# A change to a kernel

A Trainium2 kernel in raw Bass. Each change is traced through the code before it is run; then its result is given, and at the end why.

## The inputs

From the reference program:

~~~python
D_MODEL = 1024
BATCH = 1
SEQ = 256
DEPTH = 1
D_CONV = D_MODEL // 2
D_POOL = D_MODEL // 2
D_SC = D_MODEL // 2
CONV_A_K = 31
SC_K = 3
POOL_WINDOWS = (2, 4, 8, 16)
N_POOL_GROUPS = len(POOL_WINDOWS)
POOL_GROUP_DIM = D_POOL // N_POOL_GROUPS
POOL_OUT_DIM = D_MODEL // N_POOL_GROUPS
MAX_WINDOW = max(POOL_WINDOWS)
N_BRANCH = 3
PROJ_SPLITS = (D_CONV, 2 * D_CONV, 2 * D_CONV + D_POOL, 2 * D_CONV + D_POOL + D_SC,
               2 * D_CONV + D_POOL + 2 * D_SC, 2 * D_CONV + D_POOL + 3 * D_SC)
D_IN_PROJ = 2 * D_CONV + D_POOL + 3 * D_SC + N_BRANCH * D_MODEL
N_MEM = 256
XATTN_HEADS = 4
XATTN_HEAD_DIM = D_MODEL // XATTN_HEADS
MOE_GROUPS = 4
EXPERTS_PER_GROUP = 4
N_EXPERTS = MOE_GROUPS * EXPERTS_PER_GROUP
EXPERT_TOP_K = 2
D_EXPERT = D_MODEL // 4
EPS = 1e-6
GRID_W = 64
ATT_HEADS = 8
ATT_KV_HEADS = 2
ATT_HEAD_DIM = 64
ATT_Q_DIM = ATT_HEADS * ATT_HEAD_DIM
ATT_KV_DIM = ATT_KV_HEADS * ATT_HEAD_DIM
ATT_BLOCK = 128
ROPE_THETA = 10000.0
X_HEADS = 4
def setup_inputs(seed=0):
    out = dict(first_inputs(seed))
    for name, value in second_inputs(seed + 1).items():
        if name != "x":
            out[name + "_2"] = value
    return out
def setup_inputs(seed=0):
    import zlib
    import numpy as np
    out = dict(_drawn_inputs(seed))
    spreads = {}
    factors = {'pool_scale': 3.448,
     'norm_x_g': 8.0,
     'norm_mem_g': 3.503,
     'b_rg': 28.109,
     'b_re': 22.265,
     'q_norm_g_2': 8.0,
     'k_norm_g_2': 6.54,
     'conv_b_2': 3.912,
     'hg_lb_2': 2.778,
     'hg_out_norm_g_2': 3.006}
    for name, (base, spread) in spreads.items():
        noise = np.random.default_rng([zlib.crc32(name.encode()), seed]).standard_normal(out[name].shape)
        drawn = base * np.exp(spread * noise) if base else spread * noise
        out[name] = jnp.asarray(drawn.astype(out[name].dtype))
    for name, factor in factors.items():
        out[name] = (out[name] * factor).astype(out[name].dtype)
    return out
~~~

## The kernel

This version passes the check below. Parts that the changes do not touch are left out, as marked.

~~~python
from contextlib import ExitStack
import numpy as np
import concourse.bass as bass
from concourse import mybir
ALU = mybir.AluOpType
ACT = mybir.ActivationFunctionType
F32 = mybir.dt.float32
F32R = mybir.dt.float32r
BF16 = mybir.dt.bfloat16
I32 = mybir.dt.int32
AX_X = mybir.AxisListType.X
P = 128
T = 256
TT = T // P
D = 1024
DK = D // P
EPS = 1e-6
HW = 1024
RAW = 6
SPLIT = 4
# ... lines 21 to 24 left out
ACC = 4
# ... lines 26 to 30 left out
FF = 2816
# ... lines 32 to 53 left out
C_FFN = C_XO2 + 4
# ... lines 55 to 138 left out
def build(nc, stream, xt_in, memt_in, mem2t_in, small_in, const_in, mask_in, router_in, moe_in, gain_in, out_rows):
    ctx = ExitStack()
    with ctx:
        def sb(name, shape, dt=F32):
            return ctx.enter_context(nc.sbuf_tensor(name, shape, dt))
        def sem(name):
            return ctx.enter_context(nc.semaphore(name))
        psum = ctx.enter_context(nc.psum_tensor("psum", [P, 8, 512], F32))
        raw = sb("raw", [P, RAW, HW])
        WEIGHTS_AT = -(-nc.sbuf_base // 32) * 32
        wh = sb("wh", [P, SPLIT, HW], F32R)
        wl = sb("wl", [P, SPLIT, HW], F32R)
# ... lines 151 to 156 left out
        vm = sb("vm", [P, TT, D])
# ... lines 158 to 174 left out
        token = sb("token", [P, 5, TT])
        WORK = 12800
        ACT_AT = 8192
# ... lines 178 to 194 left out
        turn_h, turn_l = (at(n, Y_AT + i * PAIR, [P, TT, D], F32R) for i, n in enumerate(("turn_h", "turn_l")))
# ... lines 196 to 198 left out
        act_h, act_l = (at(n, ACT_AT + i * 4 * T, [P, 2, 2, T], F32R) for i, n in enumerate(("act_h", "act_l")))
# ... lines 200 to 245 left out
        vm_flat = vm.rearrange("p t d -> p (t d)")
# ... lines 247 to 305 left out
        kb = r(HG, T)
        hgate = r(HG, T)
        v2 = r(TT, 512)
        assert r.at <= 9216, r.at
        G = HG * T
        f_at, k_at = (DK * T + HG * T * i for i in (1, 3))
        q_back, q_forward = (ypair[:, G * i:G * (i + 1)].rearrange("p (a b) -> p a b", a=HG) for i in range(2))
        xgf = ypair[:, 0:PAIR].rearrange("p (a b) -> p a b", a=DK)
        AT_flat = ypair[:, PAIR:2 * PAIR]
        AT = AT_flat.rearrange("p (h s t) -> p h s t", h=HG, s=TT)
        Kc = sq[:, 0:HG, :]
        def view(base, *dims):
            return bass.AP(base.tensor, base.offset, [base.ap[0], *([s, n] for s, n in dims)])
        def by_side(x, start, n, h):
            return view(x[:, start:start + 1], (2 * h, n // (2 * h)), (G + h, 2), (1, h))
        aqk = memn[:, 0, 0:5, :]
        av2_T = memn[:, 0, 5, :]
        kdup = memn[:, 0, 5:7, :]
        asq2 = sq[:, 0:5, :]
        aqn = sq[:, 0:5, :]
        rtmp = sq[:, 5:7, :]
        r = Region(0)
        upad2 = r(2, 4, T + 2)
# ... lines 329 to 334 stand in the diff
        s_gain = sem("mix_gain_loaded")
        s_x = [sem(f"x_loaded{m}") for m in range(4)]
        s_first = sem("first_half_chunk_loaded")
        s_mem = sem("mem_loaded")
        s_mem2 = sem("mem2_loaded")
        s_cst = sem("const_loaded")
        s_mask = sem("mask_loaded")
        s_rt = sem("router_loaded")
        landed = [sem(f"landed{i}") for i in range(RAW)]
        hi_ready = sem("hi_ready")
        low_ready = sem("low_ready")
        half_done = sem("half_done")
        router_split = sem("router_split")
        mem_hi = sem("mem_hi")
        mem_split = sem("mem_split")
        unit_free = sem("unit_free")
        act_free = sem("act_free")
        xn_made = sem("xn_made")
        xn_hi = sem("xn_hi")
        xn_ready = sem("xn_ready")
        cx_steps = sem("cx_steps")
        ones_set = sem("ones_set")
        zeroed = sem("zeroed")
        xg_ready = sem("xg_ready")
        x_new = sem("x_new")
        gain_loaded = sem("gain_loaded")
        x_rows = sem("x_rows")
        token_sq = sem("token_sq")
# ... lines 363 to 368 stand in the diff
        xg_made = sem("xg_made")
        xg_high = sem("xg_high")
        sq_ready = sem("sq_ready")
        sq_folded = sem("sq_folded")
        sq_added = sem("sq_added")
        stats_done = sem("stats_done")
        std_ready = sem("std_ready")
        rstd_ready = sem("rstd_ready")
        memn_ready = sem("memn_ready")
        agate_sig = sem("agate_sig")
        a_glu = sem("a_glu")
        conv_a = sem("conv_a_steps")
        pads_zero = sem("pads_zero")
        pool_steps = sem("pool_steps")
        p_ready = sem("pooled_ready")
        c_ready = sem("c_ready")
        c_high = sem("c_high")
        c_split = sem("c_split")
        ln_added = sem("ln_added")
        ln_mean = sem("ln_mean")
        ln_centered = sem("ln_centered")
        ln_sq = sem("ln_sq")
# ... lines 391 to 438 left out
        sum_done = sem("sum_done")
# ... lines 440 to 471 left out
        fact_ready = sem("fact_ready")
# ... lines 473 to 536 left out
        def _(sp):
            group_at = {}
            def load(c):
                if c in MOE_HALVES:
                    p, h = MOE_HALVES[c]
                    if p not in group_at:
                        sp.wait_ge(order_ready, 1)
                        group_at[p] = nc.values_load(
                            order_i[0:1, p:p + 1], engines=[mybir.EngineType.SP], min_val=0, max_val=3,
                            skip_runtime_bounds_check_because="it is a rank among four groups")
                    src = stream[bass.ds(group_at[p] * 24 + (2 * C_MOE + h), 1)].rearrange("a p w -> (a p) w")
                else:
                    src = stream[c]
                sp.dma_start(raw[:, c % RAW, :], src).then_inc(landed[c % RAW], 16)
            for m in range(2):
                q, w = slice(2 * m, 2 * m + 2), slice(HW // 2 * m, HW // 2 * (m + 1))
                sp.dma_start(xT[:, q, :], xt_in[:, q, :]).then_inc(s_x[m], 16)
                sp.dma_start(raw[:, 0, w], stream[0][:, w]).then_inc((s_first, landed[0])[m], 16)
            for c in range(1, RAW):
                load(c)
            for c in range(RAW, HALVES):
                b = c - RAW
                if b in NATIVE:
                    sp.wait_ge(half_done, b + 1)
                else:
                    sp.wait_ge(low_ready, split_count(b))
                load(c)
# ... lines 564 to 570 stand in the diff
        def _(pe):
            units = UnitCount()
            def matmul(out, w, x, start, stop, **kw):
                return nc.tensor.matmul(out, w, x, start=start, stop=stop, **kw)
            def wait_raw(c):
                pe.wait_ge(landed[c % RAW], 16 * (c // RAW + 1))
            def wait_split(c):
                pe.wait_ge(low_ready, split_count(c))
            def free_bank(u):
                if u >= UNITS:
                    before = u - UNITS
                    pe.wait_ge(act_free if before in ACT_UNITS else unit_free, act_count(before) if before in ACT_UNITS else freed(before + 1))
            def three(out, a_h, a_l, b_h, b_l, start, stop, **kw):
                matmul(out, a_h, b_h, start, False, **kw)
                matmul(out, a_h, b_l, False, False, **kw)
                return matmul(out, a_l, b_h, False, stop, **kw)
            def columns(out, slot, x):
                for k in range(DK):
                    w = slice(k * P, (k + 1) * P)
                    last = three(out, wh[:, slot, w], wl[:, slot, w], x[0][:, k, :], x[1][:, k, :], k == 0, k == DK - 1)
                return last
            def project(n, x):
                u = units.take()
# ... lines 594 to 598 left out
            def project_rows(n, x):
                u = units.take()
                free_bank(u)
                for j in range(2):
                    c = 2 * n + j
                    wait_split(c)
                    for t in range(TT):
                        q = slice(t * P, (t + 1) * P)
                        for kk in range(DK // 2):
                            k = j * DK // 2 + kk
                            w = slice(kk * 256, (kk + 1) * 256)
                            last = three(psum[:, u % UNITS, t * 256:(t + 1) * 256], x[0][:, k, q], x[1][:, k, q],
                                         wh[:, SLOT[c], w], wl[:, SLOT[c], w], k == 0 and t == 0, k == DK - 1,
                                         skip_group_check=True)
                    last.then_inc(half_done, 1)
            def project_two(n, x, ready):
                u0 = units.take(2)
                free_bank(u0 + 1)
                for i, m, end in ((0, 0, 1), (1, 0, 1), (2, 0, 1), (0, 1, 2), (1, 1, 2), (2, 1, 2), (3, 0, 2),
# ... lines 618 to 621 left out
                    for k in range(2 * m, 2 * end):
                        if i == 0:
                            pe.wait_ge(xg_ready, DK * ready + k + 1)
                        w = slice(k * P, (k + 1) * P)
                        last = three(psum[:, (u0 + i // 2) % UNITS, (i % 2) * T:(i % 2 + 1) * T],
                                     wh[:, SLOT[c], w], wl[:, SLOT[c], w], x[0][:, k, :], x[1][:, k, :],
# ... lines 628 to 640 left out
            def native_two(n, u0):
                free_bank(u0 + 1)
                def product(i, k):
                    c = 2 * n + i
                    return matmul(psum[:, (u0 + i // 2) % UNITS, (i % 2) * T:(i % 2 + 1) * T],
                                  raw[:, c % RAW, k * P:(k + 1) * P], xgf[:, k, :],
                                  k == 0 and i % 2 == 0, k == DK - 1, skip_group_check=True)
                for k in range(2):
                    pe.wait_ge(xg_made, DK + k + 1)
                    for i in range(4):
                        if k == 0:
                            wait_raw(2 * n + i)
                        product(i, k)
                for i in range(4):
                    for k in (2, 3):
                        if i == 0:
                            pe.wait_ge(xg_made, DK + k + 1)
                        product(i, k)
                for i in range(4):
# ... lines 660 to 662 left out
                    for k in range(4, DK):
                        if i == 0:
                            pe.wait_ge(xg_made, DK + k + 1)
                        last = product(i, k)
                    last.then_inc(half_done, 1)
            def project_mix_two(n):
                u0 = units.take(2)
                free_bank(u0 + 1)
                def product(i, ks, start=False, stop=False):
                    c = 2 * n + i
                    for k in ks:
                        w = slice(k * P, (k + 1) * P)
                        last = three(psum[:, (u0 + i // 2) % UNITS, (i % 2) * T:(i % 2 + 1) * T],
                                     wh[:, SLOT[c], w], wl[:, SLOT[c], w], yh[:, k, :], yl[:, k, :],
                                     start and k == ks[0] and i % 2 == 0, stop and k == ks[-1], skip_group_check=True)
                    return last
                pe.wait_ge(mix_split, 1)
                for i in range(4):
                    wait_split(2 * n + i)
                    product(i, (0, 1), start=True)
                pe.wait_ge(rec_ready, 1)
                for i in range(4):
                    product(i, (4, 5))
                for i in range(4):
                    if i == 0:
                        pe.wait_ge(rec_ready, 2)
                    product(i, (6, 7))
                    if i == 0:
                        pe.wait_ge(mix_split, 2)
                    product(i, (2, 3), stop=True).then_inc(half_done, 1)
            def two_units(n, x, u0, wait_tile=None):
                def part(m, end=None):
# ... lines 695 to 697 left out
                    for i in range(4):
# ... lines 699 to 701 left out
                        for k in range(2 * m, 2 * end):
                            if wait_tile and i == 0:
                                wait_tile(k)
                            w = slice(k * P, (k + 1) * P)
                            last = three(psum[:, (u0 + i // 2) % UNITS, (i % 2) * T:(i % 2 + 1) * T],
                                         wh[:, SLOT[c], w], wl[:, SLOT[c], w], x[0][:, k, :], x[1][:, k, :],
# ... lines 708 to 725 left out
            def clear_sums(banks):
                pe.wait_ge(zeroed, 2)
                for b in banks:
                    matmul(psum[:, ACC + b, :], zeros[:], zeros[:, 0:1].to_broadcast([P, 512]), True, True)
# ... lines 730 to 805 left out
            def cross_values(h, pslot, bank):
                for d in range(2):
                    for m in range(TT):
                        last = matmul(psum[:, bank, d * T:(d + 1) * T], vm[:, m, h * 256 + d * P:h * 256 + (d + 1) * P],
# ... lines 810 to 890 left out
            for m in range(4):
                for i, (high, low, ready) in enumerate(((cy_h, cy_l, c_split), (ay_h, ay_l, a_split))):
# ... lines 893 to 897 left out
                    for j in range(2):
                        for k in range(4):
                            w = slice(k * 256 + j * P, k * 256 + (j + 1) * P)
                            last = three(psum[:, u % UNITS, j * T:(j + 1) * T], wh[:, SLOT[c], w], wl[:, SLOT[c], w],
# ... lines 902 to 952 left out
            def turn_x(t):
                q = slice(t * P, (t + 1) * P)
# ... lines 955 to 1017 left out
            def up_and_gate(n):
                p, _ = EXPERT_ORDER[n]
                for h in range(4):
# ... lines 1021 to 1024 left out
                    for q, w in enumerate(windows(p), FIRST_PASS[n]):
# ... lines 1026 to 1029 left out
                        for kk in range(2):
                            k = 2 * h + kk
                            col = slice(kk * 512, (kk + 1) * 512)
                            last = three(psum[:, 6 + q % 2, :], slots[:, 0, k, w * P:(w + 1) * P],
                                         slots[:, 1, k, w * P:(w + 1) * P], wh[:, SLOT[c], col], wl[:, SLOT[c], col],
# ... lines 1035 to 1042 left out
            def expert_down(n, fs):
# ... lines 1044 to 1048 left out
                for f in fs:
                    c = down_half(n) + f
                    wait_split(c)
                    for i, q in enumerate(range(FIRST_PASS[n], FIRST_PASS[n + 1])):
                        pe.wait_ge(hid_split, q + 1)
                        for h in range(2):
                            col = slice(h * 512, (h + 1) * 512)
                            last = three(psum[:, (2 * i if p == 3 else 4) + h, :], hid_h[:, q % 4, f, :], hid_l[:, q % 4, f, :],
                                         wh[:, SLOT[c], col], wl[:, SLOT[c], col],
                                         j == 0 and f == 0 and p != 1, j == 3 and f == 1 and p != 0)
                    last.then_inc(half_done, 1)
            def scatter(w):
                pe.wait_ge(y_split, max(w + 1, 2))
                for o in range(DK):
                    out = psum[:, ACC + o // 2, (o % 2) * T:(o % 2 + 1) * T]
# ... lines 1064 to 1066 left out
                    if w == 3 and o % 2:
                        last.then_inc(sum_done, 1)
# ... lines 1069 to 1088 left out
            def steps(first_chunk, count, per_pass):
                u0 = units.n
                def product(a, t, k, tok, w, c, half):
                    return matmul(psum[:, ACC + 2 * tok + half, :], a[:, t % 2, k, tok * P:(tok + 1) * P],
                                  w[:, SLOT[c], half * 512:(half + 1) * 512], False, False, skip_group_check=True)
                def down(c0, t, i):
                    pe.wait_ge(fact_high, i * 2 + (t + 1))
                    for k in range(2):
                        pe.wait_ge(hi_ready, i * per_pass + split_count(c0 + k))
                        for tok in range(TT):
                            for half in range(2):
                                product(act_h, t, k, tok, wh, c0 + k, half)
                    pe.wait_ge(fact_ready, i * 2 + (t + 1))
                    for k in range(2):
                        for tok in range(TT):
                            for half in range(2):
                                product(act_l, t, k, tok, wh, c0 + k, half)
                    for k in range(2):
                        pe.wait_ge(low_ready, i * per_pass + split_count(c0 + k))
                        for tok in range(TT):
                            for half in range(2):
                                last = product(act_h, t, k, tok, wl, c0 + k, half)
                        last.then_inc(half_done, 1)
# ... lines 1112 to 1131 stand in the diff
                    for t in range(TT):
                        for k in range(DK):
                            last = nc.tensor.transpose(psum[:, 2 * t + k // 4, (k % 4) * P:(k % 4 + 1) * P],
                                                       xT[:, k, t * P:(t + 1) * P], ident)
                        last.then_inc(x_rows, 1)
                def step(t, i):
                    c0 = 2 * (first_chunk + 2 + 3 * t)
                    for q in range(2):
                        u = u0 + 2 * t + q
                        pe.wait_ge(unit_free, i * UNITS + freed(U_FFN) + u - UNITS + 1 - U_FFN + q)
                        for j in range(2):
                            c = c0 + 2 * q + j
                            pe.wait_ge(low_ready, i * per_pass + split_count(c))
                            columns(psum[:, u % UNITS, j * T:(j + 1) * T], SLOT[c], xg).then_inc(half_done, 1)
                    down(c0 + 4, t, i)
                passes = (count - 1) // 2
                with pe.Fori(0, passes) as i:
                    step(0, i)
                    step(1, i)
                for t in range(2 * passes, count - 1):
                    step(t, 0)
                units.take(2 * (count - 1))
# ... lines 1154 to 1193 left out
            for j0 in (4, 0, 2):
                u = units.take()
                free_bank(u)
                for j in range(j0, min(j0 + 2, 5)):
                    for half in range(2):
                        last = matmul(psum[64 * half:64 * (half + 1), u % UNITS, (j - j0) * T:(j - j0 + 1) * T],
                                      head_row(10, 2 * j + half, 64), cden[0:10, 1, :], True, True)
# ... lines 1201 to 1334 left out
        def _(act):
            def fn(out, in_, f, **kw):
                return nc.scalar.activation(out, in_, f, **kw)
# ... lines 1338 to 1344 left out
            def square_part(k, m, src, ready=None, base=0):
                if k and m == 0:
                    act.wait_ge(stats_done, k)
                if ready is not None:
                    act.wait_ge(ready, base + m + 1)
                fn(sq[:, 2 * m:2 * m + 2, :], src[:, 2 * m:2 * m + 2, :], ACT.Square).then_inc(sq_ready, 1)
            def root(k, columns=False):
# ... lines 1352 to 1354 left out
                if columns:
                    fn(cols[:, 0, :], psum[:, STAT, T:T + TT], ACT.Sqrt, scale=1.0 / D, bias=eps[:])
                fn(std[:], psum[:, stat_bank(k), 0:T], ACT.Sqrt, scale=1.0 / D, bias=eps[:]).then_inc(std_ready, 1)
            def root_columns(k):
                act.wait_ge(stats_done, k + 1)
                fn(cols[:, 0, :], psum[:, STAT, T:T + TT], ACT.Sqrt, scale=1.0 / D, bias=eps[:]).then_inc(cols_root, 1)
# ... lines 1361 to 1365 left out
            def take_scaled(y, m, bank, gain_name, done):
                for j in range(2):
                    last = fn(y[:, 2 * m + j, :], bank[:, j, :], ACT.Copy, scale=sm(gain_name, 2 * m + j))
# ... lines 1369 to 1376 left out
            def next_input(n, k, name, base):
                for m in range(4):
                    q = slice(2 * m, 2 * m + 2)
                    act.wait_ge(x_new, base + m + 1)
                    if m:
                        for c in (2 * m, 2 * m + 1):
                            fn(xgf[:, c, :], xT[:, c, :], ACT.Copy, scale=sm(name, c)).then_inc(xg_made, 1)
                    act.wait_ge(xg_made, DK * n + 2 * m + 2)
                    nc.scalar.copy(xh[:, q, :], xgf[:, q, :]).then_inc(xg_high, 1)
                    square_part(k, m, xT)
            def round_high(c, i):
                act.wait_ge(landed[c % RAW], i * PASS_LANDED + 16 * (c // RAW + 1))
                if SLOT_BEFORE[c] is not None:
                    act.wait_ge(half_done, i * PASS + (SLOT_BEFORE[c] + 1))
                nc.scalar.copy(wh[:, SLOT[c], :], raw[:, c % RAW, :]).then_inc(hi_ready, 1)
# ... lines 1392 to 1401 left out
            for m in range(4):
                act.wait_ge(xn_made, m + 1)
                nc.scalar.copy(xh[:, 2 * m:2 * m + 2, :], xn[:, 2 * m:2 * m + 2, :]).then_inc(xn_hi, 1)
# ... lines 1405 to 1412 left out
            def from_unit(n, u, out, f=ACT.Copy):
# ... lines 1414 to 1434 left out
            def split_memory(i, pair, parts=range(4)):
                act.wait_ge(memn_ready, i + 1)
                for m in parts:
                    q = slice(2 * m, 2 * m + 2)
                    nc.scalar.copy(pair[:, q, :], memn[:, i, q, :]).then_inc(mem_hi, 1)
# ... lines 1440 to 1447 left out
            nc.scalar.copy(cy_h[:], cy[:]).then_inc(c_high, 1)
            from_unit(C_V1, 28, vm[:, :, 0:256])
# ... lines 1450 to 1452 left out
            from_unit(C_V1 + 1, 29, vm[:, :, 256:512])
            act.wait_ge(ln_var, 1)
            fn(lnstd, psum[:, 5, 0:T], ACT.Sqrt, scale=1.0 / 512, bias=eps[:]).then_inc(ln_std, 1)
# ... lines 1456 to 1458 left out
            for c in range(4):
                fn(actT[:, c, :], aacc[:, c, :], ACT.Silu, scale=sm("ln_g", c), bias=sm("ln_b", c)).then_inc(a_act, 1)
            from_unit(C_V1 + 2, 30, vm[:, :, 512:768])
            act.wait_ge(a_act, 4)
            nc.scalar.copy(ay_h[:], actT).then_inc(a_high, 1)
            def divide(hh):
                act.wait_ge(rsum_ready, hh + 1)
                for t in range(TT):
                    last = fn(probs[:, hh % 4, t, :], probs[:, hh % 4, t, :], ACT.Copy, scale=rsum[:, hh, t:t + 1])
                last.then_inc(probs_ready, 1)
            def copy_turned(hh, u):
# ... lines 1470 to 1472 left out
                nc.scalar.copy(probsT[:, hh % 3], unit_view(u)).then_inc(copied, 1)
            def exp(hh, scale):
# ... lines 1475 to 1477 left out
                for t in range(TT):
                    last = fn(probs[:, hh % 4, t, :], psum[:, 4 + hh % SB, t * T:(t + 1) * T], ACT.Exp,
                              scale=scale, bias=negm[:, hh, t:t + 1], accum_out=ssum[:, hh, t:t + 1])
# ... lines 1481 to 1493 left out
            def exps(base, heads, scale, turn_units, start, end, meanwhile=None, between_copies=None):
                for h in range(start, end):
                    hh = base + h
                    exp(hh, scale)
# ... lines 1498 to 1515 left out
            from_unit(C_V1B, 43, vm[:, :, 768:1024])
# ... lines 1517 to 1534 left out
            fn(cols[:, 0, :], psum[:, STAT, T:T + TT], ACT.Sqrt, scale=1.0 / D, bias=eps[:]).then_inc(std_ready, 1)
            def turn_high(t):
                act.wait_ge(x_turned, t + 1)
                for h in range(2):
                    fn(turn_h[:, t, h * 512:(h + 1) * 512], psum[:, turn_bank(t) + h, :], ACT.Copy,
                       scale=cols[:, 1, t:t + 1]).then_inc(turn_hi, 1)
            def expert_silu(q):
                fn(sg[:, q % 2, :], psum[:, 6 + q % 2, 0:T], ACT.Silu).then_inc(silu_done, 1)
            def hidden_high(q):
                act.wait_ge(hid_turned, q + 1)
                nc.scalar.copy(hid_h[:, q % 4], psum[:, 6 + q % 2, 0:T].rearrange("p (f s) -> p f s", f=2)
                               ).then_inc(hid_hi, 1)
            def sum_high(p, n):
                act.wait_ge(half_done, down_half(n) + 2)
                for i, w in enumerate(windows(p)):
                    for h in range(2):
                        nc.scalar.copy(slots[:, 0, 4 * h:4 * h + 4, w * P:(w + 1) * P],
                                       psum[:, (2 * i if p == 3 else 4) + h, :].rearrange("p (o s) -> p o s", o=4)
                                       ).then_inc(y_hi, 1)
            def take_key(m):
                act.wait_ge(half_done, 2 * (C_K2 + m) + 2)
                nc.scalar.copy(kT[:, 2 * m:2 * m + 2, :], unit_view(U_K2 + m)).then_inc(act_free, 1)
            def take_first(i):
                act.wait_ge(gathered, i + 1)
                out, got = first_view(i)
                nc.scalar.copy(out, got).then_inc(gather_act, 1)
            def take_other(j):
                act.wait_ge(gathered, others_gathered(j))
                out, got = other_view(j)
                nc.scalar.copy(out, got).then_inc(gather_act, 1)
# ... lines 1565 to 1642 left out
            def forget_sigmoid(m, unit):
                act.wait_ge(unit_free, freed(unit + 1))
                f, k = ((ff, kf), (fb, kb))[m // 2]
                h = slice(2 * (m % 2), 2 * (m % 2) + 2)
                fn(k[:, h, :], f[:, h, :], ACT.Sigmoid, scale=-1.0)
                fn(f[:, h, :], f[:, h, :], ACT.Sigmoid).then_inc(f_sig, 1)
            act.wait_ge(qk_sum, 1)
            fn(cden[0:10, 0, :], psum[0:10, 4, 0:T], ACT.Sqrt, scale=1.0 / 64, bias=eps[0:10, :]).then_inc(qk_std, 1)
# ... lines 1651 to 1661 left out
            def take_fill(n):
                act.wait_ge(half_done, 2 * (C_FILL + n) + 2)
                out = kT[:, 2 * n + 2:2 * n + 4, :] if n < 3 else vm[:, :, 256 * (n - 1):256 * n]
                nc.scalar.copy(out, psum[:, STAT, :].rearrange("p (j t) -> p j t", j=2)).then_inc(fill_free, 1)
            heads = 4, QH, 1.0 / 8, turn_units(U_GQA, QH, 2, BETWEEN)
            rec_unit = heads[3][5] + 1
            def place_k(i):
                h = 2 ** (i - 1)
                for hp in range(2):
# ... lines 1671 to 1675 left out
                    nc.scalar.copy(dst, by_side(work, k_at + hp * 2 * T, 2 * T, h)).then_inc(k_placed, 1)
# ... lines 1677 to 1688 left out
            def between_copies():
                act.wait_ge(rec_sum, 1)
                fn(cden[0:4, 0, :], psum[0:4, (heads[3][6] + 1) % UNITS, 0:T], ACT.Sqrt, scale=1.0 / 128, bias=eps[0:4, :]
# ... lines 1692 to 1708 left out
            nc.scalar.copy(vm[:, :, 768:1024], unit_view(U_V2B)).then_inc(act_free, 1)
# ... lines 1710 to 1718 left out
            act.dma_start(gain_rows, gain_in).then_inc(gain_loaded, 16)
            high.upto(2 * C_FFN + 6)
            root(10)
            def ffn_centre(f, half, i):
                act.wait_ge(unit_free, i * 4 + freed(U_FFN + 2 * f + half + 1))
                for j in (2 * half, 2 * half + 1):
                    col = SMALL["ffn_w"] + 16 * f + 4 * j
                    fn(fconv[:, f % 2, j, :], upad2[:, f % 2, j, 1:T + 1], ACT.Identity,
                       scale=small[:, bass.ds(i * 32 + (col + 1), 1)],
                       bias=small[:, bass.ds(i * 32 + (col + 3), 1)]).then_inc(fcentre, 1)
            def ffn_silu(f, i):
                act.wait_ge(fconv_steps, i * 16 + (8 * f + 4))
                fn(fconv[:, f % 2, 0:2, :], fconv[:, f % 2, 0:2, :], ACT.Silu).then_inc(fsilu, 1)
            def ffn_rounds(first, i):
                for c in (first, first + 1):
                    if c < HALVES:
                        round_high(c, i)
            def ffn_step(t, i):
                c0 = 2 * (C_FFN + 2 + 3 * t)
                ffn_rounds(c0 + 4, i)
                ffn_centre(t + 1, 0, i)
                ffn_rounds(c0 + 6, i)
                ffn_centre(t + 1, 1, i)
                ffn_silu(t + 1, i)
                ffn_rounds(c0 + 8, i)
            high.upto(2 * C_FFN + 7)
            fn(spare[:, 2:3], eps[:], ACT.Silu)
            ffn_centre(0, 0, 0)
            ffn_centre(0, 1, 0)
            ffn_silu(0, 0)
# ... lines 1749 to 1754 stand in the diff
                    act.wait_ge(sum_done, 4 + m + 1)
                    fn(sq_flat[:, 512 * m:512 * (m + 1)], psum[:, ACC + m, :], ACT.Square,
                       accum_out=token[:, h, t:t + 1]).then_inc(token_sq, 1)
                act.wait_ge(token_sq, 2 * t + 2)
                act.wait_ge(token_bias, t + 1)
                fn(token[:, 3, t:t + 1], token[:, 1, t:t + 1], ACT.Sqrt, scale=1.0 / D,
                   bias=token[:, 2, t:t + 1]).then_inc(token_root, 1)
        @block.gpsimd
        def _(pool):
            nc.gpsimd.memset(ones, 1.0).then_inc(ones_set, 1)
            nc.gpsimd.memset(apad[:, :, 0:CONV_K - 1], 0.0)
            nc.gpsimd.memset(upad[:, :, 0:PADW], 0.0)
            nc.gpsimd.memset(cpad[:, :, 0:C_K - 1], 0.0).then_inc(pads_zero, 1)
            added = [0]
            def pair(k, m):
                pool.wait_ge(sq_ready, 4 * k + m + 1)
                nc.gpsimd.tensor_tensor(sq[:, 2 * m, :], sq[:, 2 * m, :], sq[:, 2 * m + 1, :], ALU.add).then_inc(sq_folded, 1)
            def fold(k):
                if len(sum_tiles(k)) > 2:
                    for m in range(len(sum_tiles(k))):
                        pair(k, m)
                    return
                n = 3 if k in BY_COLUMNS or len(sum_tiles(k)) > 1 else 4
                pool.wait_ge(sq_ready, 4 * k + 1)
                for m in range(1, n):
                    pool.wait_ge(sq_ready, 4 * k + m + 1)
                    nc.gpsimd.tensor_tensor(sq[:, 0:2, :], sq[:, 0:2, :], sq[:, 2 * m:2 * m + 2, :],
                                            ALU.add).then_inc(sq_added, 1)
                    added[0] += 1
                    pool.wait_ge(sq_added, added[0])
                nc.gpsimd.tensor_tensor(sq[:, 0, :], sq[:, 0, :], sq[:, 1, :], ALU.add).then_inc(sq_folded, 1)
                if len(sum_tiles(k)) > 1:
                    pair(k, 3)
            for k in range(1, 5):
                fold(k)
            steps = [0]
            def then(ins):
                ins.then_inc(gate_step, 1)
                steps[0] += 1
                pool.wait_ge(gate_step, steps[0])
            pool.wait_ge(groups_ready, 1)
            for t in range(TT):
                last = nc.gpsimd.tensor_tensor(lprod[:, t, :].rearrange("p (g e) -> p g e", g=4),
                                               lt[:, t, 4:20].rearrange("p (g e) -> p g e", g=4),
                                               ohg[:, t, :].unsqueeze(2).to_broadcast([P, 4, 4]), ALU.mult)
            then(last)
            then(nc.gpsimd.tensor_tensor(lprod[:, :, 0:8], lprod[:, :, 0:8], lprod[:, :, 8:16], ALU.add))
# ... lines 1802 to 1807 stand in the diff
            v = nc.vector
            upd = [0]
            links = [0]
            def link(ins):
                ins.then_inc(chain, 1)
                links[0] += 1
                dve.wait_ge(chain, links[0])
            def tt(out, a, b, op):
                return v.tensor_tensor(out, a, b, op)
            def subtract(c, i):
                dve.wait_ge(hi_ready, i * PASS + split_count(c))
                tt(wl[:, SLOT[c], :], raw[:, c % RAW, :], f32(wh[:, SLOT[c], :]), ALU.subtract).then_inc(low_ready, 1)
            rest = Splitter(subtract)
            def full(n):
                rest.upto(2 * n + 3)
                dve.wait_ge(half_done, 2 * n + 2)
            def after(n):
                rest.upto(2 * n + 1 + SPLIT)
            def evac_scaled(n, out, k, split_next=True):
                full(n)
                u = units.take()
                tt(out, unit_view(u), two(rstd[:, k % 4, :]), ALU.mult).then_inc(unit_free, 1)
                if split_next:
                    after(n)
            def recip(k):
                dve.wait_ge(std_ready, roots(k) + 1)
                v.reciprocal(rstd[:, k % 4, :], std[:]).then_inc(rstd_ready, 1)
            def gain(name, m, also=None):
                for k in (2 * m, 2 * m + 1):
                    last = v.tensor_scalar(xh[:, k, :], xT[:, k, :], sm(name, k), None, ALU.mult)
                    if k == 2 * m and also is not None:
# ... lines 1839 to 1844 left out
            def split(m, src, h, l, done, n):
                q = slice(2 * m, 2 * m + 2)
# ... lines 1847 to 1866 left out
            v.memset(eps[:], EPS).then_inc(zeroed, 1)
# ... lines 1868 to 1880 left out
            for m in range(4):
                q = slice(2 * m, 2 * m + 2)
                tt(xn[:, q, :], xg32[:, q, :], two(rstd[:, 0, :]), ALU.mult).then_inc(xn_made, 1)
            rest.upto(4)
            for m in range(4):
                q = slice(2 * m, 2 * m + 2)
# ... lines 1887 to 1954 left out
            for n in range(4, 24):
                if n in (8, 9):
                    full(C_WIN + n)
                    h = slice(2 * (n - 8), 2 * (n - 8) + 2)
# ... lines 1959 to 1978 left out
            def split_memory(i, h, l, parts=range(4)):
                for m in parts:
                    q = slice(2 * m, 2 * m + 2)
# ... lines 1982 to 1995 left out
            for m in range(2):
                h = slice(2 * m, 2 * m + 2)
# ... lines 1998 to 2005 left out
            link(v.reciprocal(lnrstd, lnstd))
            for m in range(2):
                h = slice(2 * m, 2 * m + 2)
# ... lines 2009 to 2025 left out
            for m in range(4):
                full(C_MERGE + m)
                uc, ua = units.take(), units.take()
                q = slice(2 * m, 2 * m + 2)
# ... lines 2030 to 2045 left out
            v_dst = lambda m: vm[:, :, 256 * m:256 * (m + 1)]
# ... lines 2047 to 2051 left out
            def attention(base, heads, group, scale, take_out, between=None, ahead=None):
                def row_max(h):
# ... lines 2054 to 2058 left out
                    v.tensor_scalar(negm[:, hh, :], nmax[:, hh, :], -scale, None, ALU.mult).then_inc(neg_ready, 1)
                def invert(h):
                    hh = base + h
                    dve.wait_ge(exp_done, hh + 1)
                    v.reciprocal(rsum[:, hh, :], ssum[:, hh, :]).then_inc(rsum_ready, 1)
# ... lines 2064 to 2096 left out
            def cross_out(h, u):
                q = slice(2 * h, 2 * h + 2)
# ... lines 2099 to 2112 left out
            link(v.reciprocal(lbt[:, 5, :], lbt[:, 5, :]))
# ... lines 2114 to 2125 left out
            v.reciprocal(cols[:, 1, :], cols[:, 0, :]).then_inc(rstd_ready, 1)
# ... lines 2127 to 2204 left out
            link(v.reciprocal(gval[:], gsm[:]))
            dve.wait_ge(route_exp, 2)
            link(v.tensor_scalar(den[:], ed[:], 1.0, None, ALU.add))
            link(v.reciprocal(den[:], den[:]))
# ... lines 2209 to 2218 left out
            def hidden(f, gate, up, i):
                link_free(tt(up, gate, up, ALU.mult))
                v.tensor_copy(act_h[:, f % 2], up).then_inc(fact_high, 1)
                dve.wait_ge(fact_high, i * 2 + (f + 1))
                tt(act_l[:, f % 2], up, f32(act_h[:, f % 2]), ALU.subtract).then_inc(fact_ready, 1)
# ... lines 2224 to 2281 left out
            for m in range(4):
                dve.wait_ge(sum_done, m + 1)
                q = xT[:, 2 * m:2 * m + 2, :]
                tt(q, psum[:, ACC + m, :].rearrange("p (j t) -> p j t", j=2), q, ALU.add).then_inc(x_new, 1)
# ... lines 2286 to 2311 left out
            v.reciprocal(cols[:, 1, :], cols[:, 0, :]).then_inc(rcol_ready, 1)
# ... lines 2313 to 2339 left out
            v.reciprocal(cden[0:10, 1, :], cden[0:10, 0, :]).then_inc(qk_rstd, 1)
# ... lines 2341 to 2378 left out
            for hp in range(2):
                q = slice(2 * hp, 2 * hp + 2)
                dve.wait_ge(hq_act, hp + 1)
                tt(Kc[:, q, :], kf[:, q, :], kb[:, q, :], ALU.add).then_inc(forward_ready, 1)
            for hp in range(2):
                q = slice(2 * hp, 2 * hp + 2)
# ... lines 2385 to 2423 left out
            def split_mix(m):
                q = slice(2 * m, 2 * m + 2)
# ... lines 2426 to 2428 left out
            def beside_attention(h):
# ... lines 2430 to 2436 left out
                if h == 5:
# ... lines 2438 to 2445 left out
                    for hp in range(2):
                        q = slice(2 * hp, 2 * hp + 2)
                        tt(q_forward[:, q, :], mix2[:, 4 + 2 * hp:6 + 2 * hp, :], hgate[:, q, :], ALU.mult)
                if h == 6:
                    dve.wait_ge(rec_std, 1)
                    v.reciprocal(cden[0:4, 1, :], cden[0:4, 0, :]).then_inc(rec_rstd, 1)
# ... lines 2452 to 2455 left out
                if h == 7:
                    for hp in range(2):
# ... lines 2458 to 2463 left out
                        p = slice(4 + 2 * hp, 6 + 2 * hp)
# ... lines 2465 to 2484 left out
            def post(k, y, taken, first, name=None, weights=None):
# ... lines 2486 to 2488 left out
                v.reciprocal(cols[:, 1, :], cols[:, 0, :]).then_inc(cols_inverse, 1)
                def low(m):
                    q = slice(2 * m, 2 * m + 2)
# ... lines 2492 to 2494 left out
                for m in range(4):
                    q = slice(2 * m, 2 * m + 2)
# ... lines 2497 to 2537 left out
            def side_taps(f, half, i):
                n = 8 * f + 4 * half
                for tap in (0, 2):
                    for j in (2 * half, 2 * half + 1):
# ... lines 2542 to 2549 left out
            def ffn_pad(f, half, c, i):
                u = U_FFN + 2 * f + half
                dve.wait_ge(half_done, i * PASS + (c + 2))
                tt(upad2[:, f % 2, 2 * half:2 * half + 2, 1:T + 1], unit_view(u), two(rstd[:, 2, :]),
# ... lines 2554 to 2559 left out
            def ffn_subtract(first, i):
                for c in (first, first + 1):
                    if c < HALVES:
                        subtract(c, i)
            c0 = 2 * C_FFN
            ffn_pad(0, 0, c0, 0)
            rest.upto(c0 + 7)
            side_taps(0, 0, 0)
            ffn_pad(0, 1, c0 + 2, 0)
            side_taps(0, 1, 0)
            ffn_hidden(0, 0)
            def ffn_step(t, i):
                c0 = 2 * (C_FFN + 2 + 3 * t)
                f = t + 1
                ffn_pad(f, 0, c0, i)
                ffn_subtract(c0 + 4, i)
                side_taps(f, 0, i)
                ffn_pad(f, 1, c0 + 2, i)
                ffn_subtract(c0 + 6, i)
                side_taps(f, 1, i)
                ffn_hidden(f, i)
                ffn_subtract(c0 + 8, i)
            whole = loop_steps(C_FFN, FSTEPS, ffn_step, 4)
# ... lines 2583 to 2604 stand in the diff
    t = np.arange(T)
    def put(name, a, at=0):
        c[:a.shape[0], CONST[name] + at:CONST[name] + at + a.shape[1]] = a
    put("ident", np.eye(P))
    for i, w in enumerate(POOL_W):
        put("rcnt", np.broadcast_to(np.float32(1) / np.minimum(t[:PADW] + 1, w).astype(np.float32), (P, PADW)), PADW * i)
    inv = np.power(np.float32(10000.0), -np.arange(16, dtype=np.float32) / np.float32(16)).astype(np.float32)
    ang = np.concatenate([(t // 64).astype(np.float32)[:, None] * inv, (t % 64).astype(np.float32)[:, None] * inv], 1)
    pair = ang[:, (p % 64) // 2].T
    put("cos", np.cos(pair))
    put("sin", np.sin(pair))
    rot = np.zeros((P, P))
    rot[p[1::2], p[0::2]] = -1
    rot[p[0::2], p[1::2]] = 1
    put("rot", rot)
    for j in range(2):
        put("dup", (p[:, None] == 64 * j + p[None, :] % 64).astype(float), 128 * j)
    for j in range(5):
        put("qk_sum", (2 * j + p[:, None] // 64 == np.arange(10)[None, :]).astype(float), 10 * j)
    for h in range(HG):
        put("hg_sum", np.broadcast_to(np.arange(4)[None, :] == h, (P, 4)).astype(float), 4 * h)
    put("prio", np.broadcast_to(np.tile([4.0, 3.0, 2.0, 1.0], 2), (P, 8)))
    x = p[:, None] ^ p[None, :]
# ... lines 2628 to 2632 left out
def _tiles(w, rows, c0, width):
    return w.reshape(rows, P, -1)[:, :, c0:c0 + width].transpose(1, 0, 2).reshape(P, rows * width)
def _stream(a):
    s = np.zeros((CHUNKS, 2, P, HW), np.float32)
    def halves(w, c0):
        return [_tiles(w, DK, c0 + P * j, P) for j in range(2)]
    def row_halves(w, c0):
        return [_tiles(w[512 * j:512 * (j + 1)], 4, c0, 256) for j in range(2)]
    def units(at, w, order, c0=0, cut=halves):
        for i, u in enumerate(order):
            s[at + i] = cut(w, c0 + 256 * u)
# ... lines 2644 to 2649 left out
    units(C_V1, a["w_xkv"][0], range(3), D, row_halves)
    units(C_V1B, a["w_xkv"][0], (3,), D, row_halves)
    units(C_K2, a["w_xkv_2"][0], (0,))
    units(C_V2, a["w_xkv_2"][0], (0, 1), D, row_halves)
    units(C_FILL, a["w_xkv_2"][0], (1, 2, 3))
    units(C_FILL + 3, a["w_xkv_2"][0], (2,), D, row_halves)
    units(C_V2B, a["w_xkv_2"][0], (3,), D, row_halves)
# ... lines 2657 to 2663 left out
    def steps(first, at, count, gate, up, down):
        for e in range(count):
            g = first if e == 0 else at + 2 + 3 * (e - 1)
            s[g], s[g + 1] = gate(e), up(e)
            s[at + 3 * count - 1 if e == count - 1 else at + 3 * e + 4] = down(e).reshape(2, P, D)
    flat = s.reshape(HALVES, P, HW)
    for e in range(EXPERTS):
# ... lines 2671 to 2673 left out
        flat[2 * C_MOE + 6 * e + 4:2 * C_MOE + 6 * e + 6] = a["w_e_down"][0, e].reshape(2, P, D)
# ... lines 2675 to 2677 left out
def _small(a):
# ... lines 2679 to 2693 left out
    for f in range(FSTEPS):
        for i in range(4):
            c0 = FF * (i // 2) + 256 * f + P * (i % 2)
            for j in range(3):
                put("ffn_w", w[j, c0:c0 + P], 16 * f + 4 * i + j)
            put("ffn_w", b[c0:c0 + P], 16 * f + 4 * i + 3)
# ... lines 2700 to 2714 left out
def kernel(**inputs):
# ... lines 2716 to 2720 left out
    arrays = {
# ... lines 2722 to 2730 left out
        "gain": np.ascontiguousarray(np.broadcast_to(a["post_ffn_g_2"].reshape(1, D), (P, D))),
# ... lines 2732 to 2734 left out
    out = nc.dram_tensor("out_rows", (P, TT, D), F32, kind="ExternalOutput").ap()
# ... lines 2736 to 2738 left out
    return np.ascontiguousarray(got.transpose(1, 0, 2).reshape(T, D))[None]
~~~

## The check

Each version is built for the chip and then run in the instruction-level simulator with its race detector on. The run must end, and the outputs must be finite and agree with the reference within bounds. A version can fail by a data race, a semaphore race, a deadlock, NaN or inf, wrong values, a read of memory that it has not written, or a refusal by the build. The simulator fills memory that was never written with NaN and refuses most reads of bytes that still belong to an earlier tile.

## Change 1, to the kernel above

~~~diff
--- before.py
+++ after.py
@@ -329,6 +329,7 @@
         fconv = r(2, 4, T)
         y_rows = r(TT, D)
         assert r.at <= ACT_AT
+        residual_rows = vm[:, 0, 0:512]
         gain_rows = kT[:].rearrange("p k t -> p (k t)")[:, 0:D]
         sq_flat = sq[:].rearrange("p k t -> p (k t)")
         s_small = sem("small_loaded")
@@ -363,6 +364,10 @@
         token_bias = sem("token_bias")
         token_root = sem("token_root")
         out_ready = sem("out_ready")
+        residual_copied = sem("residual_copied")
+        token_inverse = sem("token_inverse")
+        first_rows_scaled = sem("first_rows_scaled")
+        pool_out = sem("pool_out")
         cols_root = sem("cols_root")
         cols_inverse = sem("cols_inverse")
         rows_made = sem("rows_made")
@@ -564,7 +569,10 @@
             for t in range(TT):
                 for h in range(2):
                     half = slice(512 * h, 512 * (h + 1))
-                    sp.wait_ge(out_ready, 2 * t + h + 1)
+                    if t == 0 and h == 1:
+                        sp.wait_ge(pool_out, 1)
+                    else:
+                        sp.wait_ge(out_ready, (1, 0, 2, 3)[2 * t + h])
                     sp.dma_start(out_rows[:, t, half], y_rows[:, t, half]).then_inc(stored, 16)
             sp.wait_ge(stored, 64)
         @block.tensor
@@ -1112,20 +1120,14 @@
                 def down_last(c0, t):
                     pe.wait_ge(low_ready, split_count(c0 + 1))
                     pe.wait_ge(fact_high, t + 1)
-                    for half in range(2):
-                        for w in (wh, wl):
-                            for k in range(2):
-                                product(act_h, t, k, 0, w, c0 + k, half)
-                    pe.wait_ge(fact_ready, t + 1)
-                    for half in range(2):
-                        for k in range(2):
-                            last = product(act_l, t, k, 0, wh, c0 + k, half)
-                        last.then_inc(sum_done, 1)
-                    for half in range(2):
-                        for a, w in ((act_h, wh), (act_h, wl), (act_l, wh)):
-                            for k in range(2):
-                                last = product(a, t, k, 1, w, c0 + k, half)
-                        last.then_inc(sum_done, 1)
+                    for tok in range(TT):
+                        for half in range(2):
+                            for a, w in ((act_h, wh), (act_h, wl), (act_l, wh)):
+                                if a is act_l and tok == 0 and half == 0:
+                                    pe.wait_ge(fact_ready, t + 1)
+                                for k in range(2):
+                                    last = product(a, t, k, tok, w, c0 + k, half)
+                            last.then_inc(sum_done, 1)
                 def turn_residual():
                     pe.wait_ge(x_new, 4 * 6)
                     pe.wait_ge(unit_free, freed(U_FFN + 2 * count))
@@ -1749,6 +1751,8 @@
             after(C_FFN + 1)
             loop_steps(C_FFN, FSTEPS, ffn_step)
             fn(spare[:, 0:1], eps[:], ACT.Sqrt)
+            act.wait_ge(x_rows, 1)
+            nc.scalar.copy(residual_rows, psum[:, 1, :]).then_inc(residual_copied, 1)
             for t in range(TT):
                 for h in range(2):
                     m = 2 * t + h
@@ -1802,6 +1806,11 @@
             nc.gpsimd.tensor_tensor(lsel[:], lprod[:, :, 0:4], lprod[:, :, 4:8], ALU.add).then_inc(lsel_ready, 1)
             for k in (5, 7, 9, 10):
                 fold(k)
+            pool.wait_ge(residual_copied, 1)
+            pool.wait_ge(first_rows_scaled, 1)
+            pool.wait_ge(token_inverse, 1)
+            nc.gpsimd.scalar_tensor_tensor(y_rows[:, 0, 512:1024], y_rows[:, 0, 512:1024], token[:, 4, 0:1],
+                                           residual_rows, ALU.mult, ALU.add).then_inc(pool_out, 1)
         @block.vector
         def _(dve):
             units = UnitCount()
@@ -2583,22 +2592,33 @@
             for t in range(2 * whole, FSTEPS - 1):
                 ffn_step(t, 0)
             dve.wait_ge(gain_loaded, 16)
-            for t in range(TT):
-                for h in range(2):
-                    half = slice(512 * h, 512 * (h + 1))
-                    dve.wait_ge(token_sq, 2 * t + h + 1)
-                    last = tt(y_rows[:, t, half], psum[:, ACC + 2 * t + h, :], gain_rows[:, half], ALU.mult)
-                    if h == 0:
-                        v.tensor_scalar(token[:, 2, t:t + 1], token[:, 0, t:t + 1], 1.0 / D, EPS, ALU.mult, ALU.add
-                                        ).then_inc(token_bias, 1)
-                link(last)
+            def by_gain(t, h):
+                half = slice(512 * h, 512 * (h + 1))
+                dve.wait_ge(token_sq, 2 * t + h + 1)
+                last = tt(y_rows[:, t, half], psum[:, ACC + 2 * t + h, :], gain_rows[:, half], ALU.mult)
+                if h == 0:
+                    v.tensor_scalar(token[:, 2, t:t + 1], token[:, 0, t:t + 1], 1.0 / D, EPS, ALU.mult, ALU.add
+                                    ).then_inc(token_bias, 1)
+                return last
+            def token_inverses(t):
                 dve.wait_ge(token_root, t + 1)
-                link(v.reciprocal(token[:, 4, t:t + 1], token[:, 3, t:t + 1]))
+                v.reciprocal(token[:, 4, t:t + 1], token[:, 3, t:t + 1]).then_inc(token_inverse, 1)
+                dve.wait_ge(token_inverse, t + 1)
+            def add_rows(t, h):
+                half = slice(512 * h, 512 * (h + 1))
                 dve.wait_ge(x_rows, t + 1)
-                for h in range(2):
-                    half = slice(512 * h, 512 * (h + 1))
-                    v.scalar_tensor_tensor(y_rows[:, t, half], y_rows[:, t, half], token[:, 4, t:t + 1],
-                                           psum[:, 2 * t + h, :], ALU.mult, ALU.add).then_inc(out_ready, 1)
+                v.scalar_tensor_tensor(y_rows[:, t, half], y_rows[:, t, half], token[:, 4, t:t + 1],
+                                       psum[:, 2 * t + h, :], ALU.mult, ALU.add).then_inc(out_ready, 1)
+            by_gain(0, 0)
+            by_gain(0, 1).then_inc(first_rows_scaled, 1)
+            dve.wait_ge(first_rows_scaled, 1)
+            token_inverses(0)
+            add_rows(0, 0)
+            by_gain(1, 0)
+            link(by_gain(1, 1))
+            token_inverses(1)
+            add_rows(1, 0)
+            add_rows(1, 1)
 def _constants():
     c = np.zeros((P, NCONST), np.float32)
     p = np.arange(P)
~~~

### Trace

1. The diff, in order.
   - Names: `residual_rows = vm[:, 0, 0:512]`, an fp32 [128, 512] view with no new space.
   - Semaphores: `residual_copied`, `token_inverse`, `first_rows_scaled`, `pool_out`.
   - SP: the store of `y_rows[:, 0, 512:1024]` waits on `pool_out`; the other three index `(1, 0, 2, 3)`.
   - PE: `down_last` becomes one nest over `tok`, `half` and operand pair, banks ACC+0 to ACC+3.
   - ACT: a wait on `x_rows` and a copy of PSUM bank 1 into `residual_rows`.
   - Pool: three waits and one `scalar_tensor_tensor` in place on `y_rows[:, 0, 512:1024]`.
   - DVE: the tail is split into `by_gain`, `token_inverses` and `add_rows`; the row 0, half 1 add is gone.

2. PE products. The old code ran, for token tile 0, `act_h` with `wh` and `wl` on both halves, then `act_l`. The new nest gives (tok, half) = (0,0), (0,1), (1,0), (1,1), each with six products: three pairs by two k. That is 24 products before and after, into bank 4 + 2*tok + half. Each bank receives the same terms; only the addition order inside a bank changes, which is rounding.
   Is `act_l` read early? `if a is act_l and tok == 0 and half == 0` puts `pe.wait_ge(fact_ready, t + 1)` before its first read. Later reads follow on the same queue. `fact_high` and `low_ready` are waited for before the nest. Operand protection is intact.

3. `sum_done` gains one at each (tok, half) end, in bank order 4, 5, 6, 7. ACT waits for `4 + m + 1`, thus 5, 6, 7, 8, and reads bank ACC + m. At 5, bank 4 has all its products and PE is on bank 5. At 6, bank 5 is complete; at 8, bank 7. The Trainium skill says matmuls complete in program order, so no count arrives early, and PE and ACT are on different banks.

4. ACT's copy. `turn_residual` writes `psum[:, 2 * t + k // 4, ...]`: t = 0 fills bank 0 with k 0..3 and bank 1 with k 4..7, then `last.then_inc(x_rows, 1)`. Bank 1 is therefore columns 512 to 1023 of token tile 0, the half the removed DVE add read with 2*0+1. After count 1, PE writes only banks 2 and 3, then ACC banks. DVE reads bank 0 for row 0 and banks 2 and 3 for row 1. Nobody else touches bank 1 beside the copy.
   An fp32 PSUM read with an SBUF write is legal for ScalarE.

5. Can that new wait hold ACT in a cycle? It stands after `loop_steps(C_FFN, FSTEPS, ffn_step)`, so all roundings, centres and Silus are issued. `turn_residual` needs `x_new` 24 and `unit_free` from DVE's FFN evacuation, which uses those already issued ACT results. None of these needs a square that stands after the new wait, or `token_sq`. Whether PE transposes before or after `down_last`, its inputs come from work ahead of the new wait. The chain terminates.

6. Do the bytes of `vm[:, 0, 0:512]` still have a reader? They held attention values, and PE reads them in `cross_values`. The transposes stand later on PE, behind `pe.wait_ge(x_new, 4 * 6)`, which requires the last residual update before the FFN. So `x_rows` 1 follows the printed value reads through PE order and the DVE updates. Printed FFN names include `upad2`, `fconv`, `y_rows`, `act_h/l`, `sq` and `kT`; none is `vm`. Uses of `vm_flat` are in omitted lines, so only the printed readers are settled.

7. DVE trips. `by_gain(0,0)` waits for `token_sq` 1, reads bank 4, then writes `token[:, 2, 0:1]` and raises `token_bias` to 1. `by_gain(0,1)` waits for 2, reads bank 5 and returns its `tt`, which raises `first_rows_scaled` to 1. DVE waits for that before reading `y_rows` again. This replaces the old `link(last)` at the same place, so both row 0 products are covered by in-order completion.
   `token_inverses(0)` waits for `token_root` 1, raises `token_inverse` to 1 and waits for it. `add_rows(0,0)` reads bank 0 after `x_rows` 1.
   Then `by_gain(1,0)` and `(1,1)` wait for 3 and 4 and read banks 6 and 7; `link` protects them. `token_inverses(1)` reaches 2, and the two adds read banks 2 and 3 after `x_rows` 2. `token_sq` keeps ACT's square and DVE's read of each bank apart.

8. Does ACT's statistic cycle break? For t = 0 it needs `token_sq` 2, its own, and `token_bias` 1 from `by_gain(0,0)`. For t = 1 it needs `token_bias` 2 from `by_gain(1,0)`. DVE reaches that after `token_root` 1, which ACT issued earlier. No mutual wait forms.

9. Pool's instruction. Operands: `y_rows[:, 0, 512:1024]`, scalar `token[:, 4, 0:1]`, `residual_rows`, all SBUF fp32, so the no-PSUM rule is respected; that is what the copy is for. Writers: `by_gain(0,1)`, covered by `first_rows_scaled`; the reciprocal, covered by `token_inverse` 1; ACT's copy, covered by `residual_copied`. All are completion increments on engine instructions.
   Could the second increment of `token_inverse` satisfy the wait for 1 wrongly? Both come from DVE in order, the second after a wait on the first, so 1 always means column 0. DVE meanwhile writes `token[:, 4, 1:2]` and row 1, disjoint bytes.
   Does GpSimd accept this opcode? The Trainium skill does not list it for that engine, nor forbid it; the form and argument order match DVE's call. A small build risk stays.

10. SP. `out_ready` values are 1 for (0,0), 2 for (1,0), 3 for (1,1). The tuple gives 1, then index 2 gives 2, index 3 gives 3; index 1 is never used because that store waits for `pool_out` 1. Four stores give 64 on `stored`, matching `sp.wait_ge(stored, 64)`.

11. Semaphores grow by four against the 256 on the core, of which some are reserved; the full total cannot be formed from the printed lines.

12. Forecast: no race, stale read or cycle follows from the printed code. The riskiest new access is Pool's in-place update, closed by `pool.wait_ge(first_rows_scaled, 1)` with the waits for `token_inverse` and `residual_copied`. Residual doubts are the opcode on GpSimd, the semaphore total and hidden `vm_flat` uses. A pass is the likeliest result.

Verdict before the run: it passes the check (chance of passing: 84 in 100).

### Result

The version was refused by the build.

~~~text
ValueError: I-9098: Engine Pool is invalid for TensorScalarPtr instruction. Must be DVE. A scalar_tensor_tensor runs only on the Vector engine (DVE), and the compiler refuses the program. Use nc.vector.scalar_tensor_tensor
  line 2756, in kernel: build(nc, *args, out)
  line 1766, in build: @block.gpsimd
  line 1812, in _: nc.gpsimd.scalar_tensor_tensor(y_rows[:, 0, 512:1024], y_rows[:, 0, 512:1024], token[:, 4, 0:1],
~~~

## Trying a fix

The build refuses the call that the change adds at the end of the Pool block: `nc.gpsimd.scalar_tensor_tensor` becomes a TensorScalarPtr instruction, which the message allows only on DVE. Step 9 raised this opcode as a small risk and left it open. The repair must keep `y * token + residual` on Pool. The kernel already runs `tensor_tensor` there, with `ALU.mult`, `ALU.add` and a `to_broadcast` operand, so two such instructions do the work and leave DVE without the add. The second reads what the first wrote, so `pool_out` reaches 1 and is waited for between them. The finished half then means `pool_out` 2, and SP's store must wait for 2. No other printed Pool line uses this opcode.

~~~diff
--- before.py
+++ after.py
@@ -571,5 +571,5 @@
                     half = slice(512 * h, 512 * (h + 1))
                     if t == 0 and h == 1:
-                        sp.wait_ge(pool_out, 1)
+                        sp.wait_ge(pool_out, 2)
                     else:
                         sp.wait_ge(out_ready, (1, 0, 2, 3)[2 * t + h])
@@ -1810,6 +1810,9 @@
             pool.wait_ge(first_rows_scaled, 1)
             pool.wait_ge(token_inverse, 1)
-            nc.gpsimd.scalar_tensor_tensor(y_rows[:, 0, 512:1024], y_rows[:, 0, 512:1024], token[:, 4, 0:1],
-                                           residual_rows, ALU.mult, ALU.add).then_inc(pool_out, 1)
+            nc.gpsimd.tensor_tensor(y_rows[:, 0, 512:1024], y_rows[:, 0, 512:1024],
+                                    token[:, 4, 0:1].to_broadcast([P, 512]), ALU.mult).then_inc(pool_out, 1)
+            pool.wait_ge(pool_out, 1)
+            nc.gpsimd.tensor_tensor(y_rows[:, 0, 512:1024], y_rows[:, 0, 512:1024],
+                                    residual_rows, ALU.add).then_inc(pool_out, 1)
         @block.vector
         def _(dve):
~~~

Both Pool instructions are now of a kind that this block already builds, and the arithmetic is the same multiply and add. The wait for `pool_out` 1 orders the in-place read, and the store waits for both increments. No semaphore or space is added. The remaining risks are the broadcast of a [128, 1] column on Pool, and a fault the refusal hid, such as a reader of `vm` in a left-out line. Both look small. Chance of passing: 88 in 100.

The patched version passed the check.

The run confirms that the build accepts the broadcast column on Pool and that the check finds no fault in the program, the `vm` view and the wait for `pool_out` 2 included; the patched version was not run on a chip. The patch cures the fault for the check and keeps the half row on Pool. It gives up the fused form: Pool now makes two passes over the half row, with a wait between them.

## Why change 1 failed

The deciding rule comes from the message: a `scalar_tensor_tensor` is a Vector engine instruction. It is about engine and opcode, so fp32 operands that all lie in SBUF do not help, and no ordering is reached. Before the change, all four of these adds in the tail were issued on `v`, which is `nc.vector`; the change moved one of them to Pool.

On a chip. The build refuses this version, so no program exists and nothing reaches a chip.

The trace in hindsight. Step 9 reached the deciding line and asked the right question, "Does GpSimd accept this opcode?", then let it go on "the form and argument order match DVE's call". A matching call shape says nothing about which engine may run the instruction. The printed Pool lines before the change use `memset` and `tensor_tensor`, so this was the first printed use of that opcode on Pool. That did not prove a refusal, but it made the opcode the largest open risk, and step 12 ranked the ordering of the in-place update above it.

Step 2 is wrong that the addition order inside a bank changes. In the old code too each bank received `act_h` with `wh`, `act_h` with `wl`, then `act_l` with `wh`, k 0 before k 1 each time. Only the order across banks 4 and 5 changed, so not even rounding differs there; the slip did not touch the result. Step 10 counts correctly: the index `2 * t + h` equals 1 only for the store diverted to `pool_out`. The ordering in steps 3 to 9 was first tested by the run of the patched version, which kept those waits and found no race.

To carry over. When a change moves an instruction to another engine, check that the engine accepts that opcode as well as the operand memories; a `scalar_tensor_tensor` belongs on the Vector engine, and Pool's printed use of `tensor_tensor` does not license it.
